# A change to a kernel

A Trainium2 kernel in raw Bass. Each change is traced through the code before it is run; then its result is given, and at the end why.

## The inputs

From the reference program:

~~~python
D_MODEL = 1024
BATCH = 1
SEQ = 512
DEPTH = 1
DEC_BATCH = 8
DEC_SEQ = 1
PAST_LEN = 256
PAGE_SIZE = 128
N_META = 16
MIX_WIDTH = D_MODEL
H_M = 4
D_V_M = MIX_WIDTH // 2 // H_M
D_QK_M = D_V_M // 2
H_DA = 4
D_V_DA = MIX_WIDTH // 2 // H_DA
D_QK_DA = D_V_DA // 2
CHUNK = 128
Q_BLOCK = 128
N_GROUPS = 4
EXPERTS_PER_GROUP = 8
N_EXPERTS = N_GROUPS * EXPERTS_PER_GROUP
TOP_K_IN_GROUP = 2
D_EXPERT = D_MODEL // 4
EPS = 1e-6
FORGET_BIAS = 3.0
PROJ_SIZES = (H_M * D_QK_M, H_M * D_QK_M, H_M * D_V_M, H_M * D_V_M, H_M, H_M,
              H_DA * 2 * D_QK_DA, H_DA * 2 * D_QK_DA, H_DA * D_V_DA)
PROJ_WIDTH = sum(PROJ_SIZES)
kernel_name = 'hymba_mlstm_diffattn_hmoe_step'
~~~

The reference program's inputs, by name, type and shape:

~~~text
x_prompt: float32 [1, 512, 1024]
x_sample: float32 [8, 1, 1024]
cache_k: float32 [1, 20, 128, 4, 128]
cache_v: float32 [1, 20, 128, 4, 128]
state_C: float32 [1, 8, 4, 128, 64]
state_n: float32 [1, 8, 4, 64]
state_m: float32 [1, 8, 4]
page_table: int32 [8, 2]
meta_tokens: float32 [16, 1024]
norm_mix: float32 [1, 1024]
w_in: float32 [1, 1024, 3080]
b_gates: float32 [1, 8]
head_norm_m: float32 [1, 128]
lambda_q1: float32 [1, 64]
lambda_k1: float32 [1, 64]
lambda_q2: float32 [1, 64]
lambda_k2: float32 [1, 64]
head_norm_da: float32 [1, 128]
w_out: float32 [1, 1024, 1024]
norm_ffn: float32 [1, 1024]
w_group: float32 [1, 1024, 4]
b_group: float32 [1, 4]
w_router: float32 [1, 1024, 32]
b_router: float32 [1, 32]
w_gate_e: float32 [1, 32, 1024, 256]
w_up_e: float32 [1, 32, 1024, 256]
w_down_e: float32 [1, 32, 256, 1024]
norm_final: float32 [1024]
~~~

## The kernel

This version passes the check below. Parts that the changes do not touch are left out, as marked.

~~~python
import math
from contextlib import ExitStack
import concourse.bass as bass
from concourse import mybir
D = 1024
SEQ = 512
NMETA = 16
NDEC = 8
PAST = 256
PAGE = 128
NPAGES = PAST // PAGE
NPOOL = 20
H = 4
DQ = 64
DV = 128
NEXP = 32
NGRP = 4
EPG = NEXP // NGRP
DE = 256
KC = D // 128
FC = DE // 128
EPS = 1e-6
LAM_INIT = 0.8 - 0.6 * math.exp(-0.3 * 0)
NT = SEQ // 128
T4 = NT
S0 = 32
N4 = S0 + NDEC
TOK = SEQ + N4
NTILES = NT + 1
SLOTS = 64
PAIRS = NEXP // 2
ASSIGN = 2 * (SEQ + NMETA + NDEC)
XBLOCKS = (ASSIGN - 1) // SLOTS
XPAIRS = (XBLOCKS + 1) // 2 + 1
XBLOCKS = 2 * XPAIRS
XROW = NEXP * SLOTS
DUMP = XROW + XBLOCKS * SLOTS
GROWS = DUMP + 256
SECOND = 1024
assert TOK <= SECOND
NPAIRS = GROWS // 128
NOROW = 1 << 20
NOROOM = 4096
MAXQ = (SEQ + NMETA + NDEC) // SLOTS
STATIC = PAIRS + 1
LASTLY = (T4, 0, 1, 2, 3)
NSETS = 3
EARLY = NSETS
FULL = 10
TURNS = [(n, n) for n in range(FULL + 1)] + [(FULL, PAIRS)] + [(n, n) for n in range(FULL + 1, PAIRS)]
STATIC = len(TURNS)
LAST = {n: i for i, (n, c) in enumerate(TURNS)}
W_COLS = dict(mqk=0, mv=512, mo=1024, gates=1536, dq=1544, dk=2056, dv=2568)
BLOCKS = ["dv", "dq", "dk", "mqk", "mv", "mo", "wo0", "wo1"]
PROJ = BLOCKS[:6]
FEATURE = ("dq", "dk", "mqk")
UNITS = [(j, h) for j in (4, 0, 1, 2, 3) for h in range(H)]
def nrows(j):
    return 128 if j < NT else N4
def col(j):
    return 128 * j
def schedule():
    order = [("xt", 0), ("xt", 1)]
    for m in range(NT):
        order += [("acc", "dv", m)] + ([("xt", m + 2)] if m + 2 < NTILES else [])
    order += [("small", "dv")]
    def block(b):
        items = [("acc", b, m) for m in range(4)] + [("small", b)]
        if b != "dv" and b != "mo":
            items += [("ft", b)]
        if b == "dk":
            items += [("tok", "dk", j) for j in range(NT)]
        if b == "mqk":
            items += [("tok", "mk", j) for j in range(NT)]
        return items
    dk = block("dk")
    order += block("dq") + [("gates",)]
    for m in range(4):
        order += [dk[m], ("decscore", 2 * m), ("decscore", 2 * m + 1)] + ([("rowexp",)] if m == 1 else [])
    order += dk[4:] + [("rows",)]
    mqk, mv, mo = block("mqk"), block("mv"), block("mo")
    back = [("rct",)] + mqk[:1] + [("decsm",)] + mqk[1:] + [("dect",)] + mv[:1] + [("decmix",)] + mv[1:3] + [("decmix2",)]
    back += mv[3:4] + [("decsel",)] + mv[4:] + mo[:2]
    halves = lambda items: [part for i in items for part in ([("pre",) + i[1:], i] if i[0] == "acc" else [i])]
    back = halves(back)
    work = {"pre": 4, "acc": 4, "small": 4, "decmix": 3, "decmix2": 3}
    done, selected = 0, False
    total = sum(work.get(i[0], 1) for i in back)
    whole, normed, prev = [], None, None
    for n, u in enumerate(UNITS):
        if prev:
            order.append(("tp",) + prev)
        order.append(("qk",) + u)
        if normed is not None:
            order.append(("ona", normed))
        while back and (n == len(UNITS) - 1 or done + work.get(back[0][0], 1) / 2 < total * (n + 1) / len(UNITS)):
            done += work.get(back[0][0], 1)
            selected |= back[0][0] == "decsel"
            order.append(back.pop(0))
        if normed is not None:
            order.append(("oa", normed))
            normed = None
        if prev:
            order.append(("pv",) + prev)
            whole += [prev[0]] if prev[1] == H - 1 else []
        if selected and whole and n < len(UNITS) - 1:
            normed = whole.pop(0)
            order.append(("hsa", normed))
        prev = u
    inner = tuple(i[1] for i in order if i[0] == "hsa")
    outer = [j for j in range(NTILES) if j not in inner]
    fill = iter(halves(mo[2:4]) + mo[4:] + [("wa", j, half) for j in range(NT) for half in range(2)] + [("wa", T4, 0)])
    more = lambda: [next(fill)]
    sig = iter([("sig", j, half) for j in range(NTILES) for half in range(2)])
    gate = lambda: [next(sig)]
    norm = lambda kind: [(kind, j) for j in outer]
    order += [("decay", 0)] + more() + [("tp",) + prev, ("mqk_s", 0)] + more() + [("pv",) + prev] + norm("hsa")
    order += [("decay", 1), ("mpa", 0)] + gate() + more() + [("mqk_s", 1)] + norm("ona") + more() + [("mpb", 0), ("decay", 2)]
    order += norm("oa") + gate() + more() + [("mpa", 1)] + gate() + more() + [("mqk_s", 2)] + gate() + more()
    order += [("mpb", 1), ("decay", 3), ("mdec1",)] + more() + [("mpa", 2)] + gate() + more() + [("mqk_s", 3), ("wsk",)] + more()
    order += [("mpb", 2)] + gate() + more() + [("mpa", 3)] + gate() + more() + [("mdec2",), ("mpb", 3)] + more()
    order += [("hs", 0), ("hs", 1)] + gate() + [("on", 0)] + gate() + [("hs", 2), ("on", 1), ("cfin",)] + more()
    order += gate() + [("ot", 0)]
    assert not list(fill) and not list(sig)
    for j in range(NTILES):
        order += [(k, j + d) for k, d in (("hs", 3), ("on", 2), ("ot", 1)) if j + d < NTILES]
        norm = [("rt", j - 1), ("xn", j - 1)] if j else []
        order += norm + [("wo", j, 0)] if j == T4 else [("wo", j, 0)] + norm
        order += [("wo", j, 1)] if j < T4 else []
        order += [("logit", j - 1)] if j else []
        order += [("mdec3",)] if j == 2 else []
    order += [("rt", T4), ("xn", T4), ("logit", T4), ("rank",), ("invert",), ("order",), ("weights",)]
    return order
ORDER = schedule()
def small_bank(b):
    return "a0" if b == "mo" else "t"
def last_half(item):
    return item[0] == "wo" and (item[2] == 1 or item[1] == T4)
def banks_of(item):
    kind = item[0]
    if kind == "xt":
        return ("Sa",) if item[1] % 2 == 0 else ("Sb",)
    if kind == "acc":
        return ("a%d" % (item[2] % 2),)
    if kind in ("wo", "wa"):
        return ("a%d" % item[2],)
    if kind == "small":
        return (small_bank(item[1]),)
    if kind == "tp":
        return ("t", "m") if item[1] < NT else ("m",)
    if kind == "tok":
        return ("pt"[item[2] % 2],)
    if kind == "rt":
        return ("Sb" if item[1] < T4 else "Sa",)
    return {"ot": ("Sa",), "gates": ("t", "p"), "ft": ("p",),
            "rct": ("t",), "decsm": ("t",), "dect": ("p",), "decmix": ("t",), "decmix2": ("p",), "decsel": ("t",), "qk": ("Sa", "Sb"), "pv": ("p",),
            "mqk_s": ("Sa", "Sb"), "mpa": ("t",), "mpb": ("p",), "oa": ("t",), "mdec2": ("t",), "cfin": ("t",),
            "logit": ("t",), "rank": ("p",), "invert": ("t",)}.get(kind, ())
def fillings():
    count, nth = {}, {}
    for item in ORDER:
        for b in banks_of(item):
            region = b.rstrip("2")
            nth[item, b] = count.get(region, 0)
            count[region] = count.get(region, 0) + 1
    return nth, count
NTH, TOTAL = fillings()
NCONST = 15
NFIN = 5
def counted(match, base=0):
    return {item: base + n + 1 for n, item in enumerate(i for i in ORDER if match(i))}
RSQ = counted(lambda i: i[0] in ("hsa", "hs") or last_half(i), NTILES)
SUMS = counted(lambda i: i[0] in ("hsa", "hs"))
NORMED = counted(lambda i: i[0] in ("ona", "on"))
INNER = [i for i in ORDER[:ORDER.index(("decay", 0))] if i[0] == "hsa"]
OFF = [0, 512, 896, 1152]
def build(nc, x_prompt, x_sample, cache_k, cache_v, state_C, state_n, state_m, page_table, meta_tokens,
# ... lines 178 to 182 left out
    ALU, ACT, AX = mybir.AluOpType, mybir.ActivationFunctionType, mybir.AxisListType
    ctx = ExitStack()
    with ctx:
        def sb(name, shape, dt=f32):
            return ctx.enter_context(nc.sbuf_tensor(name, shape, dt))
        def sem(name):
            return ctx.enter_context(nc.semaphore(name))
        def dram(name, shape):
            return nc.dram_tensor(name, shape, f32, kind="Internal").ap()
# ... lines 192 to 199 left out
        XHT = sb("XHT", [128, 2 * NTILES * D + KC * TOK])
        X = XHT[:, 0:NTILES * D].rearrange("p (j d) -> p j d", d=D)
        HO = XHT[:, NTILES * D:2 * NTILES * D].rearrange("p (j d) -> p j d", d=D)
        hT = XHT[:, 2 * NTILES * D:].rearrange("p (k t) -> p k t", t=TOK)
        WS = sb("WS", [128, 18432])
        FT = sb("FT", [128, 12 * TOK])
        DVt = sb("DVt", [128, NTILES, H * DV])
        MVA = sb("MVA", [128, NTILES, H, DV + 1])
        MO = sb("MO", [128, NTILES, H * DV])
        MK = sb("MK", [128, NTILES, H * DQ])
# ... lines 210 to 222 left out
        RC = sb("RC", [128, NTILES, 68])
# ... lines 224 to 252 left out
        mqkT = FT[:, 8 * TOK:12 * TOK].rearrange("p (m t) -> p m t", t=TOK)
        feat = {"dq": dqT, "dk": dkT, "mqk": mqkT}
        hn = [HO[:, 0, :], HO[:, 1, :]]
        tokst = [HO[:, n // 2, 512 * (n % 2):512 * (n % 2) + 512] for n in range(6)]
        blkslot = [WS[:, 4096 * s:4096 * (s + 1)].rearrange("p (k n) -> p k n", n=512) for s in range(3)]
        SC = WS[:, 12288:18432]
        GB = SC[:, 0:H * TOK].rearrange("p (h t) -> p h t", t=TOK)
        WTs = [(SC[:, o:o + 1280], SC[0:NMETA, o + 1280:o + 1280 + TOK]) for o in (2208, 4040)]
        P2 = [SC[:, o:o + 2 * 528].rearrange("p (m s) -> p m s", m=2) for o in (2208, 4040)]
        AT = SC[:, 5096:5096 + 640].rearrange("p (b t) -> p b t", t=128)
        R = SC[:, 4040:4040 + TOK]
# ... lines 264 to 273 left out
        qring = [MVA[:, n, :, :].rearrange("p h d -> p (h d)")[:, 0:512] for n in range(NTILES)] + [kring[4]]
        vring = kring[:4] + [HO[:, n, 0:512] for n in range(4)]
        C0 = WS[:, 8192:8192 + 2048].rearrange("p (b d) -> p b d", d=DQ)
        QB = WS[:, 10240:10240 + 2048].rearrange("p (b d) -> p b d", d=DQ)
        dvflat = DVt[:, :, :].rearrange("p a b -> p (a b)")
        sqd, junk2 = dvflat[:, 0:D], dvflat[:, D:2 * D]
        bank = [ctx.enter_context(nc.psum_tensor("bank%d" % n, [128, 512], f32)) for n in (0, 1)]
        Sps = ctx.enter_context(nc.psum_tensor("scores", [128, 2, 1024], f32))
        pt_, pp_ = (ctx.enter_context(nc.psum_tensor(n, [128, 512], f32)) for n in ("bank_t", "bank_p"))
        PS = {"a0": bank[0], "a1": bank[1], "t": pt_, "p": pp_, "m": Sps[:, 1, 896:1024]}
# ... lines 284 to 307 left out
        q_in = [sem("q_in%d" % n) for n in range(6)]
        vpage_in = [sem("vpage_in%d" % n) for n in range(8)]
        page_used = sem("page_used")
        vpage_used = sem("vpage_used")
        pages_ready, ptab_in = sem("pages_ready"), sem("ptab_in")
        qk64_in = sem("qk64_in")
# ... lines 314 to 347 left out
        XG = [DVt[:, 0:2, :].rearrange("p a b -> p (a b)"), DVt[:, 2:4, :].rearrange("p a b -> p (a b)")]
        mvflat = MVA[:, :, :, :].rearrange("p a b c -> p (a b c)")
        YO = [mvflat[:, 0:D], mvflat[:, D:2 * D]]
        hflat = XHT[:, 2 * NTILES * D:]
        xT = [hflat[:, 2048 + 1024 * s:3072 + 1024 * s].rearrange("p (k t) -> p k t", t=128) for s in range(2)]
        SG = [dvflat[:, 2048 + 256 * s:2304 + 256 * s] for s in range(2)]
        AB = [mvflat[:, 2048 + 256 * s:2304 + 256 * s] for s in range(2)]
# ... lines 355 to 358 left out
        def piece(n):
            at[0] += n
            return moflat[:, at[0] - n:at[0]]
        L = Lt[:, :, :]
# ... lines 363 to 369 left out
        MM = piece(96).bitcast(bf16)
# ... lines 371 to 374 left out
        GONE = piece(NPAIRS)
        CX = piece(32 * MAXQ)
# ... lines 377 to 392 left out
        def onehots(lo, pairs):
            inp = mvscr[:, lo:lo + 640].bitcast(bf16).rearrange("p (n r) -> p n r", r=128)
            hit = mvscr[:, lo + 640:lo + 640 + 10 * pairs].rearrange("p (n a) -> p n a", n=10)
            out = mvscr[:, lo + 640 + 10 * pairs:lo + 640 + 20 * pairs].bitcast(bf16).rearrange("p (n o a) -> p n o a", n=10, o=2)
            return inp, hit, out
        first_onehots = onehots(1100, EARLY)
        later_onehots = onehots(0, NPAIRS - EARLY)
        TE = sb("TE", [1, XBLOCKS + 1], i32)
        TP = nold[0:1, 0, 0:NEXP].bitcast(i32)
        pw = sb("pw", [128, 2, NTILES])
        YG = [WS[:, 2 * D * j:2 * D * (j + 1)].rearrange("p (c d) -> p c d", c=2) for j in range(NTILES)]
        def before(eng, item, b):
            if NTH[item, b]:
                eng.wait_ge(freed[b.rstrip("2")], NTH[item, b])
        def after(eng, item, b):
            eng.wait_ge(filled[b.rstrip("2")], NTH[item, b] + 1)
        def drained(eng, item, b):
            eng.wait_ge(freed[b.rstrip("2")], NTH[item, b] + 1)
        def reuse(eng, done, turns):
            if not (isinstance(turns, int) and turns == 0):
                eng.wait_ge(done, turns)
        def count(kind, *rest):
            n = 0
            for item in ORDER:
                if item[0] == kind:
                    n += 1
                    if item[1:] == rest:
                        return n
        def further_blocks(eng):
            return eng.value_load(TE[0:1, XBLOCKS:XBLOCKS + 1], min_val=0, max_val=XBLOCKS)
        def further(eng, more, pair):
            with eng.If(more > 2):
                with eng.Fori(1, XPAIRS) as i:
                    with eng.If(more > 2 * i):
                        pair(i)
        DEC = [(b, p) for b in range(NDEC) for p in range(NPAGES)]
        UIDX = {u: n for n, u in enumerate(UNITS)}
        block = ctx.enter_context(nc.Block())
        @block.sync
        def _(sp):
# ... lines 433 to 445 left out
            def load_x(j):
                sp.dma_start(X[:, j, :], x_prompt[0, 128 * j:128 * (j + 1), :]).then_inc(x_in[j], 16)
            def load_block(n):
                b = BLOCKS[n]
                if n >= 3:
                    sp.wait_ge(block_used, n - 2)
                src = (w_out[0].rearrange("(k p) n -> p k n", k=KC)[:, :, 512 * int(b[2]):512 * int(b[2]) + 512]
                       if b[:2] == "wo" else
                       w_in[0].rearrange("(p k) n -> p k n", k=KC)[:, :, W_COLS[b]:W_COLS[b] + 512])
                sp.dma_start(blkslot[n % 3], src).then_inc(block_in[n % 3], 16)
            def gate(w, e):
                sp.dma_start(Wgu[w][:, 0], w_gate_e[0, e].rearrange("(p k) n -> p k n", k=KC)).then_inc(gate_in[w // 2], 16)
            def up(w, e):
                sp.dma_start(Wgu[w][:, 1], w_up_e[0, e].rearrange("(p k) n -> p k n", k=KC)).then_inc(up_in[w // 2], 16)
            def down(w, e):
                sp.dma_start(Wdn[w], w_down_e[0, e].rearrange("(p f) n -> p f n", f=FC)).then_inc(dn_in[w // 2], 16)
# ... lines 462 to 475 left out
            for item in ORDER:
# ... lines 477 to 479 left out
                if kind == "small":
# ... lines 481 to 496 left out
                    elif item[1] == "dv":
# ... lines 498 to 502 left out
                        sp.dma_start(v_sample[0, :, 0].rearrange("t h d -> t (h d)"),
                                     DVt[S0:N4, T4, :]).then_inc(v_out, 16)
                    elif item[1] == "mqk":
                        sp.dma_start(dec_mq, MQ4[S0:N4]).then_inc(dm_out, 16)
                        sp.dma_start(dec_mk, MK[S0:N4, T4, :]).then_inc(dm_out, 16)
                elif kind == "decscore" and item[1] + len(qring) < NDEC:
                    b = item[1]
                    sp.wait_ge(page_used, NPAGES * (b + 1))
                    sp.dma_start(qring[b], dec_q[b + len(qring)].partition_broadcast(128)).then_inc(q_in[b], 16)
                elif kind == "tok":
                    name, j = item[1:]
                    if name == "dk":
# ... lines 515 to 522 left out
                elif kind == "rows":
                    sp.wait_ge(g_out, 16)
                    sp.wait_ge(squares, NTILES)
                    sp.dma_start(GB, g_rows.rearrange("h t -> (h t)").partition_broadcast(128)
                                 .rearrange("p (h t) -> p h t", t=TOK)).then_inc(g_in, 16)
                elif kind == "dect":
                    sp.wait_ge(dec_coef, 1)
                    sp.dma_start(dec_ps.rearrange("(r a) -> r a", a=1), Sq[:, PAST:PAST + 1],
# ... lines 531 to 565 left out
                elif kind == "xn":
# ... lines 567 to 571 left out
                    if j == 3:
# ... lines 573 to 575 left out
                        down(3, 3)
                elif kind == "ot" and item[1] == 0:
                    after(sp, ("mpb", H - 1), "p")
                    after(sp, ("wa", T4, 0), "a0")
# ... lines 580 to 582 left out
                elif kind == "cfin":
# ... lines 584 to 587 left out
                    sp.dma_start(gfin, norm_final.partition_broadcast(128)).then_inc(gfin_in, 16)
            sp.wait_ge(block_used, len(BLOCKS))
            gate(2, 2)
            gate(3, 3)
# ... lines 592 to 604 left out
            def next_gate_up(n):
                ids[n] = [sp.value_load(TP[0:1, 2 * n + u:2 * n + u + 1], min_val=0, max_val=NEXP - 1) for u in range(2)]
                sp.wait_ge(gate_filled, LAST[n - NSETS] + 1)
                for u in range(2):
                    gate(2 * (n % NSETS) + u, ids[n][u])
                sp.wait_ge(gu_filled, LAST[n - NSETS] + 1)
                for u in range(2):
                    up(2 * (n % NSETS) + u, ids[n][u])
# ... lines 613 to 627 left out
                def both(load, signal):
                    load(0, ids[0])
                    with sp.If(second > 0):
                        load(1, ids[1])
                    with sp.If(second < 1):
                        sp.nop().then_inc(signal[0], 16)
# ... lines 634 to 642 left out
            for j in range(NT):
                for c in range(2):
                    sp.dma_start(YG[j][:, c], src[128 * j:128 * (j + 1), c]).then_inc((x_back, y_in)[c][j], 16)
            for n, j in enumerate(LASTLY):
                if j < NT:
                    for half in range(2):
# ... lines 649 to 658 left out
        def _(pool):
            steps = [0]
            def link(ins):
                steps[0] += 1
                ins.then_inc(pool_step, 1)
                pool.wait_ge(pool_step, steps[0])
# ... lines 665 to 673 left out
            def decode_masks():
                for m, o in ((mask1, 0), (mask2, 16)):
                    link(pool.memset(m[:, :], 0.0))
                    for g in range(4):
                        link(pool.affine_select(out=m[:, :], in_=m[:, :], compare_op=ALU.not_equal, fill=1.0,
                                                base=-(36 * g + o), pattern=[[-1, H]], channel_multiplier=1))
                link(pool.memset(sel[:, :], 0.0))
                for g in range(4):
                    for h in range(H):
                        link(pool.affine_select(out=sel[:, S0:N4], in_=sel[:, S0:N4], compare_op=ALU.not_equal, fill=1.0,
                                                base=-(32 * g + h), pattern=[[-H, NDEC]], channel_multiplier=1))
                pool.nop().then_inc(sel_made, 1)
            def rsqrt(dst, src, width, wait_sem, wait_val):
                pool.wait_ge(wait_sem, wait_val)
                link(pool.tensor_scalar(dst, src, 1.0 / width, EPS, ALU.mult, ALU.add))
                n = dst.shape[1]
                pool.tensor_tensor(dst, dst, neghalf[0:dst.shape[0], 0:n], ALU.pow).then_inc(rsq, 1)
                roots[0] += 1
                pool.wait_ge(rsq, roots[0])
            for j in range(NTILES):
                n = nrows(j)
                rsqrt(rr[0:n, j:j + 1], ss[0:n, j:j + 1], D, squares, j + 1)
            link(pool.memset(maskneg[:, :], 0.0))
            link(pool.memset(ones[:, :], 1.0))
            link(pool.affine_select(out=maskneg[:, :], in_=maskneg[:, :], compare_op=ALU.is_ge, fill=-1e30,
                                    base=0, pattern=[[-1, 128]], channel_multiplier=1))
            link(pool.affine_select(out=tri[:, :], in_=ones[:, :], compare_op=ALU.is_gt, fill=0.0,
                                    base=0, pattern=[[1, 128]], channel_multiplier=-1))
            link(pool.iota(pidx[:, :], [[0, 1]], base=0, channel_multiplier=1))
            link(pool.iota(iscr[:, 0:8], [[-1, 8]], base=8, channel_multiplier=0))
            link(pool.tensor_copy(kiota[:, :], iscr[:, 0:8]))
            link(pool.iota(iscr[:, 0:MAXQ], [[SLOTS, MAXQ]], base=SLOTS, channel_multiplier=0))
            link(pool.tensor_copy(qiota[:, :], iscr[:, 0:MAXQ]))
            link(pool.iota(iscr[:, 0:32], [[1, 32]], base=0, channel_multiplier=0))
            link(pool.tensor_copy(eidx[:, :], iscr[:, 0:32]))
            link(pool.iota(iscr[:, 0:XBLOCKS], [[1, XBLOCKS]], base=0, channel_multiplier=0))
            link(pool.tensor_copy(xiota[:, :], iscr[0:1, 0:XBLOCKS]))
            link(pool.iota(iscr[:, :], [[1, 128]], base=0, channel_multiplier=0))
            link(pool.tensor_copy(riota[:, :], iscr[:, :]))
            link(pool.iota(iscr[:, 0:NPAIRS], [[128, NPAIRS]], base=0, channel_multiplier=0))
            link(pool.tensor_copy(piota[:, :], iscr[:, 0:NPAIRS]))
            link(pool.iota(iscr[:, 0:2 * NTILES], [[SECOND // 128, 2], [1, NTILES]], base=1, channel_multiplier=0))
            link(pool.tensor_copy(tokf[:, :], iscr[:, 0:2 * NTILES]))
            link(pool.memset(valid[:, 0:NT], 1.0))
            link(pool.memset(valid[:, NT:], 0.0))
            link(pool.memset(valid[0:NMETA, NT:], 1.0))
            link(pool.memset(valid[S0:N4, NT:], 1.0))
            pool.nop().then_inc(const_made, 1)
            def gather(dst, cache, b, p, signal):
                pool.indirect_dma_start(
                    dst, None, cache[0].rearrange("n t h d -> (n t) (h d)"),
                    bass.IndirectOffsetOnAxis(ap=pages[:, b * NPAGES + p:b * NPAGES + p + 1].bitcast(u32), axis=0))\
                    .then_inc(signal, 16)
            pool.wait_ge(pages_ready, 1)
            for n, (b, p) in enumerate(DEC):
                if n >= 4:
                    pool.wait_ge(page_used, n - 3)
                gather(kring[n % 4], cache_k, b, p, page_in[n % 4])
                if n == 3:
                    decode_masks()
            for n, (b, p) in enumerate(DEC):
                if n < 4:
                    pool.wait_ge(page_used, n + 13)
                elif n == 4:
                    pool.wait_ge(tok_out, 16 * 6)
                    pool.wait_ge(rows_exp, 1)
                elif n >= 8:
                    pool.wait_ge(vpage_used, n - 7)
                gather(vring[n % 8], cache_v, b, p, vpage_in[n % 8])
            for item in ORDER:
                kind = item[0]
                if kind == "decay":
                    h = item[1]
                    WT, WTm = WTs[h % 2]
                    pool.wait_ge(decay_made, h + 1)
                    for i in range(NT):
                        blk = WT[:, OFF[i]:OFF[i] + 128]
                        link(pool.affine_select(out=blk, in_=blk, compare_op=ALU.is_ge, fill=0.0, base=0,
                                                pattern=[[1, 128]], channel_multiplier=-1))
                    pool.affine_select(out=WTm[:, 0:NMETA], in_=WTm[:, 0:NMETA], compare_op=ALU.is_ge, fill=0.0, base=0,
                                       pattern=[[1, NMETA]], channel_multiplier=-1).then_inc(decay_masked, 1)
                    pool.wait_ge(decay_masked, h + 1)
                elif kind in ("hsa", "hs"):
                    j = item[1]
                    n = nrows(j)
                    heads = slice(4, 8) if kind == "hsa" else slice(0, 4)
                    rsqrt(rr8[0:n, j, heads], ss8[0:n, j, heads], DV, sums_ready, SUMS[item])
                elif last_half(item):
                    j = item[1]
                    n = nrows(j)
                    rsqrt(rr[0:n, 5 + j:6 + j], ss[0:n, 5 + j:6 + j], D, squares, NTILES + j + 1)
            pool.wait_ge(ids_ready, 1)
            pool.wait_ge(xrow_out, 16 * NTILES)
            def fetch(i):
                s = i % 2
                c = TURNS[i][1]
                if i >= EARLY:
                    pool.wait_ge(ids_ready, 2)
                if i >= 2:
                    pool.wait_ge(xt_filled, i - 1)
                pool.indirect_dma_start(XG[s], None, tok_rows,
                                        bass.IndirectOffsetOnAxis(ap=slot_ids[:, c, 0:1].bitcast(u32), axis=0),
                                        bounds_check=TOK - 1, oob_is_err=False).then_inc(xg_in[s], 16)
            def store(i):
                s = i % 2
                c = TURNS[i][1]
                pool.wait_ge(y0, i + 1)
                pool.wait_ge(y1, i + 1)
                pool.indirect_dma_start(out_rows, bass.IndirectOffsetOnAxis(ap=slot_ids[:, c, 1:2].bitcast(u32), axis=0),
                                        YO[s], None, bounds_check=2 * SECOND - 1, oob_is_err=False).then_inc(y_out[s], 16)
            for i in range(3):
                fetch(i)
# ... lines 786 to 798 left out
            def further_pair(i):
# ... lines 800 to 802 left out
                pool.indirect_dma_start(XG[0], None, tok_rows,
                                        bass.IndirectOffsetOnAxis(ap=row_ids[:, :].bitcast(u32), axis=0),
                                        bounds_check=TOK - 1, oob_is_err=False).then_inc(xg_in[0], 16)
                pool.wait_ge(y0, y_due)
                pool.wait_ge(y1, y_due)
# ... lines 808 to 811 left out
                pool.indirect_dma_start(out_rows, bass.IndirectOffsetOnAxis(ap=out_ids[:, :].bitcast(u32), axis=0),
                                        YO[0], None, bounds_check=2 * SECOND - 1, oob_is_err=False).then_inc(y_out[0], 16)
                pool.wait_ge(y_out[0], out_due)
                pool.reg_add(out_due, out_due, 16)
            more = further_blocks(pool)
            further(pool, more, further_pair)
            pool.nop().then_inc(all_out, 1)
            for k, j in enumerate(LASTLY):
                n = nrows(j)
                rsqrt(rr[0:n, 10 + j:11 + j], ss[0:n, 10 + j:11 + j], D, fsq, k + 1)
        @block.scalar
        def _(act):
            steps = [0]
            def link(ins):
                steps[0] += 1
                ins.then_inc(act_step, 1)
                act.wait_ge(act_step, steps[0])
# ... lines 829 to 841 left out
            def copy(dst, src, scale=1.0):
                return act.activation(dst, src, ACT.Copy, scale=scale)
            for item in ORDER:
                kind = item[0]
                if kind == "gates":
# ... lines 847 to 856 left out
                    act.activation(rE[:, :], rE[:, :], ACT.Ln, bias=1.0).then_inc(rows_ln, 1)
                elif kind == "acc":
                    b, m = item[1:]
                    after(act, item, "a%d" % (m % 2))
                    src = PS["a%d" % (m % 2)]
                    if b in FEATURE:
                        scale = DQ ** -0.5 if b == "dq" or (b == "mqk" and m >= 2) else 1.0
                        ins = copy(feat[b][:, m, 0:512], src[:, :], scale)
                    elif b == "dv":
                        ins = copy(DVt[:, m, :], src[:, :])
                    elif b == "mv":
                        if m == 0:
                            act.wait_ge(page_used, len(DEC))
                        ins = copy(MVA[:, m, :, 0:DV], src[:, :].rearrange("p (h d) -> p h d", d=DV))
                    else:
                        if m == 0:
                            after(act, ("decsel",), "t")
                        ins = act.activation(MO[:, m, :], src[:, :], ACT.Exp, scale=-1.0)
                    ins.then_inc(freed["a%d" % (m % 2)], 1)
                elif kind == "small":
                    b = item[1]
                    r = small_bank(b)
                    after(act, item, r)
                    for u in range(2):
# ... lines 881 to 884 left out
                        elif b == "dk":
                            ins = copy(tokst[1][0:N4, cols], src)
                        elif b == "mqk":
                            ins = copy(MK[0:N4, T4, :], src, DQ ** -0.5) if u else copy(MQ4, src)
                        elif b == "dv":
                            ins = copy(DVt[0:N4, T4, cols], src)
                        elif b == "mv":
                            ins = copy(MVA[0:N4, T4, 2 * u:2 * u + 2, 0:DV], src.rearrange("p (h d) -> p h d", d=DV))
                        else:
                            ins = act.activation(MO[0:N4, T4, cols], src, ACT.Exp, scale=-1.0)
                    ins.then_inc(freed[r], 1)
                elif kind == "ft":
                    b = item[1]
                    after(act, item, "p")
                    src = PS["p"][:, 0:4 * N4].rearrange("p (m t) -> p m t", t=N4)
                    copy(vT4[:, :, :] if b == "mv" else feat[b][:, :, 512:TOK], src).then_inc(freed["p"], 1)
                elif kind == "tok":
                    name, j = item[1:]
                    r = "pt"[j % 2]
# ... lines 904 to 909 left out
                elif kind == "rowexp":
# ... lines 911 to 915 left out
                    act.activation(lam[:, 2:4], lam[:, 0:2], ACT.Exp).then_inc(lam_exp, 1)
                elif kind == "rct":
                    after(act, item, "t")
                    copy(RC[:, 0:NT, :], PS["t"][:, 0:NT * 68].rearrange("p (j r) -> p j r", r=68))
                    copy(RC[0:N4, T4, :], PS["t"][0:N4, NT * 68:NTILES * 68]).then_inc(freed["t"], 1)
                elif kind == "decsm":
                    act.wait_ge(dec_max, 1)
                    act.activation(Sq[:, 0:PAST + 1], Sq[:, 0:PAST + 1], ACT.Exp, bias=dcol[:, 1:2],
                                   accum_out=dcol[:, 2:3]).then_inc(dec_exp, 1)
                elif kind == "qk":
# ... lines 926 to 930 left out
                    P = P2[u % 2]
# ... lines 932 to 944 left out
                elif kind == "pv":
# ... lines 946 to 953 left out
                    act.activation(HO[0:n, j, 512 + DV * h:512 + DV * (h + 1)], PS["p"][0:n, 0:DV], ACT.Copy,
                                   scale=rsum[0:n, UIDX[j, h]:UIDX[j, h] + 1]).then_inc(freed["p"], 1)
                elif kind == "decay":
                    h = item[1]
                    WT, WTm = WTs[h % 2]
# ... lines 959 to 972 left out
                elif kind == "cfin":
                    after(act, item, "t")
                    copy(cfin, PS["t"][:, 0:H * DQ].rearrange("p (h d) -> p h d", d=DQ))
                    copy(nfin, PS["t"][0:1, 256:512]).then_inc(freed["t"], 1)
                elif kind in ("hsa", "hs"):
                    j = item[1]
                    n = nrows(j)
                    if SUMS[item] > 1:
                        act.wait_ge(sums_ready, SUMS[item] - 1)
                    if kind == "hsa":
                        drained(act, ("pv", j, H - 1), "p")
                        drained(act, ("decsel",), "t")
                        after(act, ("decmix2",), "p")
                    else:
# ... lines 987 to 1024 left out
            def first_half(i):
                s = i % 2
                act.wait_ge(dn_filled, i + 1)
                if i >= 2:
                    act.wait_ge(y_out[s], 16 * (i // 2))
                copy(YO[s][:, 0:512], Sps[:, 0, 0:512]).then_inc(y0, 1)
# ... lines 1031 to 1042 left out
            def further_pair(i):
                act.wait_ge(gu_filled, i + STATIC)
                act.activation(SG[0], PS["p"][:, 0:DE], ACT.Silu).then_inc(silu_done, 1)
                act.wait_ge(at_filled, i + STATIC)
                copy(aT[0], Sps[:, 1, 512:768].rearrange("p (f t) -> p f t", t=128)).then_inc(at_evac, 1)
                act.wait_ge(dn_filled, i + STATIC)
                copy(YO[0][:, 0:512], Sps[:, 0, 0:512]).then_inc(y0, 1)
# ... lines 1050 to 1060 left out
        def _(dve):
            v = nc.vector
            steps = [0]
            def link(ins):
                steps[0] += 1
                ins.then_inc(dve_step, 1)
                dve.wait_ge(dve_step, steps[0])
# ... lines 1068 to 1087 left out
            def tbanks(item):
                if banks_of(item) == ("a0", "a1"):
                    return [("a0", bank[0]), ("a1", bank[1])]
                b = banks_of(item)[0]
                return [(b, Sps[:, b == "Sb", 0:512]), (None, Sps[:, b == "Sb", 512:1024])]
# ... lines 1093 to 1164 left out
            def mask_products(b, m, dst):
                dve.wait_ge(sel_made, 1)
                after(dve, item, b)
                v.tensor_tensor(dst.rearrange("p (h d) -> p h d", d=DV), PS[b][:, :].rearrange("p (h d) -> p h d", d=DV),
                                m[:, :, None].to_broadcast([128, H, DV]), ALU.mult).then_inc(freed[b], 1)
# ... lines 1170 to 1183 left out
            def rows_found(pairs):
                n = pairs.stop - pairs.start
                tile, row = PS["t"][:, 0:n], PS["t"][:, n:2 * n]
                gone = GONE[:, pairs]
                link(v.tensor_scalar(gone, tile, 0.0, float(NOROW), ALU.is_equal, ALU.mult))
                link(v.scalar_tensor_tensor(gone, tile, 128.0, gone, ALU.mult, ALU.add))
                link(v.tensor_tensor(slot_ids[:, pairs, 1], gone, row, ALU.add))
                return v.tensor_scalar(slot_ids[:, pairs, 0], slot_ids[:, pairs, 1], NOROW | SECOND - 1, None, ALU.bitwise_and)
            for item in ORDER:
# ... lines 1193 to 1244 left out
                elif kind == "decscore":
# ... lines 1246 to 1254 left out
                    if b == NDEC - 1:
                        dve.wait_ge(page_used, len(DEC))
                        link(v.memset(MVA[:, :, :, DV:DV + 1], 1.0))
                elif kind == "decsm":
# ... lines 1259 to 1288 left out
                elif kind == "qk":
# ... lines 1290 to 1294 left out
                    P = P2[u % 2]
# ... lines 1296 to 1317 left out
                elif kind in ("mpa", "mpb"):
                    h = item[1]
                    if item == ("mpa", 0):
                        dve.wait_ge(sums_ready, len(INNER))
                    b = "t" if kind == "mpa" else "p"
                    after(dve, item, b)
# ... lines 1324 to 1341 left out
                elif kind in ("ona", "on"):
                    j = item[1]
                    n = nrows(j)
                    att = kind == "ona"
                    dve.wait_ge(rsq, RSQ["hsa" if att else "hs", j])
                    ho = HO[0:n, j, 512:1024] if att else HO[0:n, j, 0:512]
                    hd = ho.rearrange("p (u d) -> p u d", d=DV)
# ... lines 1349 to 1391 left out
                    def first(onehot, vals, best, width, tmp):
                        bw = lambda a: a[:, :, None].to_broadcast([128, NTILES, width])
                        link(v.tensor_tensor(tmp, vals, bw(best), ALU.is_equal))
                        link(v.tensor_tensor(tmp, tmp, kiota[:, None, 0:width].to_broadcast([128, NTILES, width]), ALU.mult))
                        link(v.tensor_reduce(key, tmp, AX.X, ALU.max))
                        link(v.tensor_tensor(onehot, tmp, bw(key), ALU.is_equal))
# ... lines 1398 to 1505 left out
            def late_rows():
                gsum, ex, p1 = c5[1], c5[5], c5[7]
                dve.wait_ge(gexp, 2)
                link(v.tensor_reduce(gsum, Gx, AX.X, ALU.add))
                link(v.tensor_scalar(p1, ex, 1.0, None, ALU.add))
                link(v.tensor_tensor(p1, p1, gsum, ALU.mult))
                link(v.reciprocal(pw[:, 0, :], p1))
                link(v.tensor_tensor(pw[:, 1, :], pw[:, 0, :], ex, ALU.mult))
                dve.wait_ge(late_filled, 1)
                rows_found(slice(EARLY, NPAIRS)).then_inc(ids_ready, 1)
            def rows_in(dst):
                for half in range(2):
                    ins = v.tensor_tensor(dst[:, 4 * half:4 * half + 4, :],
                                          bank[half][:, :].rearrange("p (k t) -> p k t", t=128),
                                          gffn[:, 4 * half:4 * half + 4, None].to_broadcast([128, 4, 128]), ALU.mult)
                return ins
            def rows_of(i):
                s = i % 2
                dve.wait_ge(xt_filled, i + 1)
                if i >= 2:
                    dve.wait_ge(gu_filled, i - 1)
                rows_in(xT[s]).then_inc(xt_evac, 1)
            def second_half(i):
                s = i % 2
                dve.wait_ge(dn_filled, i + 1)
                if i >= 2:
                    dve.wait_ge(y_out[s], 16 * (i // 2))
                v.tensor_copy(YO[s][:, 512:1024], Sps[:, 0, 512:1024]).then_inc(y1, 1)
            def finish(k):
                j = LASTLY[k]
                r = slice(0, 128) if j < NT else slice(S0, N4)
                dve.wait_ge(rsq, 4 * NTILES + k + 1)
                if k == 0:
                    dve.wait_ge(gfin_in, 16)
                for c in ((slice(0, D),) if j == T4 else (slice(0, 512), slice(512, D))):
                    v.scalar_tensor_tensor(X[r, j, c], X[r, j, c], rr[r, 10 + j:11 + j], gfin[r, c],
                                           ALU.mult, ALU.mult).then_inc(yfin, 1)
# ... lines 1543 to 1556 left out
            def further_pair(i):
                dve.wait_ge(xt_filled, i + STATIC)
                rows_in(xT[0]).then_inc(xt_evac, 1)
                dve.wait_ge(silu_done, i + STATIC)
                v.tensor_tensor(AB[0], SG[0], PS["p"][:, DE:2 * DE], ALU.mult).then_inc(act_done, 1)
                dve.wait_ge(dn_filled, i + STATIC)
                v.tensor_copy(YO[0][:, 512:1024], Sps[:, 0, 512:1024]).then_inc(y1, 1)
# ... lines 1564 to 1582 left out
        def _(pe):
            def transpose_rows(rows, item, j):
                n = nrows(j)
                names = banks_of(item)
                for half in range(2):
                    b = names[min(half, len(names) - 1)]
                    if half == 0 or len(names) == 2:
                        before(pe, item, b)
                    dst = bank[half][:, :] if len(names) == 2 else Sps[:, b == "Sb", 512 * half:512 * half + 512]
                    for k in range(4):
                        mm = pe.transpose(dst[:, 128 * k:128 * k + n], rows[0:n, 4 * half + k:D:KC], ident[0:n, 0:n])
                    if len(names) == 2 or half == 1:
                        mm.then_inc(filled[b], 1)
            def find_rows(buffers, pairs):
                in_onehot, _, pair_onehot = buffers
                for n in range(10):
                    mm = pe.matmul(PS["t"][:, 0:2 * pairs], in_onehot[:, n, :],
                                   pair_onehot[:, n].rearrange("p o a -> p (o a)"), start=(n == 0), stop=(n == 9))
                return mm
            def mix_values(dst, rows):
                before(pe, item, dst)
                for b in rows:
                    for p in range(NPAGES):
                        n = b * NPAGES + p
                        pe.wait_ge(vpage_in[n % 8], 16 * (n // 8 + 1))
                        mm = pe.matmul(PS[dst][32 * (b % 4):32 * (b % 4) + 32, :], Wd[:, p, :], vring[n % 8],
                                       start=(p == 0), stop=(p == NPAGES - 1))
                    if b % 4 < 3:
                        mm.then_inc(vpage_used, 2)
                    else:
                        mm.then_inc(filled[dst], 1)
                        after(pe, item, dst)
                        pe.nop().then_inc(vpage_used, 2)
            for item in ORDER:
                kind = item[0]
# ... lines 1618 to 1700 left out
                elif kind == "decsm":
                    pe.wait_ge(page_used, len(DEC))
                    before(pe, item, "t")
                    for p in range(NPAGES):
# ... lines 1705 to 1744 left out
                elif kind == "tp":
                    j, h = item[1:]
                    n = 128 if j < NT else NMETA
                    P = P2[UIDX[j, h] % 2]
# ... lines 1749 to 1813 left out
                elif kind == "oa":
                    j = item[1]
                    n = nrows(j)
                    pe.wait_ge(ho_ready, NORMED["ona", j])
                    before(pe, item, "t")
                    for k in range(4):
# ... lines 1820 to 1900 left out
            def rows_out(src):
                for k in range(KC):
                    mm = pe.transpose(bank[k // 4][:, 128 * (k % 4):128 * (k % 4) + 128], src[:, k:D:KC], ident[:, :])
                return mm
            def gate_up(gu, rows, w, due):
                for g, (loaded, done) in enumerate(((gate_in, gate_filled), (up_in, gu_filled))):
                    pe.wait_ge(loaded[w // 2], due)
                    for k in range(KC):
                        for u in range(2):
                            mm = pe.matmul(gu[64 * u:64 * u + 64, DE * g:DE * g + DE], rows[:, k, 64 * u:64 * u + 64],
                                           Wgu[w + u][:, g, k, :], start=(k == 0), stop=(k == KC - 1))
                    mm.then_inc(done, 1)
            def turned(src):
                for f in range(FC):
                    mm = pe.transpose(Sps[:, 1, 512 + 128 * f:640 + 128 * f], src[:, f:DE:FC], ident[:, :])
                return mm
            def down(act_t, w):
                for half in range(2):
                    for f in range(FC):
                        for u in range(2):
                            mm = pe.matmul(Sps[64 * u:64 * u + 64, 0, 512 * half:512 * half + 512],
                                           act_t[:, f, 64 * u:64 * u + 64],
                                           Wdn[w + u][:, f, 512 * half:512 * half + 512],
                                           start=(f == 0), stop=(f == FC - 1))
                return mm
            def xt(i):
                pe.wait_ge(xg_in[i % 2], 16 * (i // 2) + 16)
                if i:
                    pe.wait_ge(xt_evac, i)
                rows_out(XG[i % 2]).then_inc(xt_filled, 1)
            def dn(i):
                n = TURNS[i][0]
                w = 2 * (n % NSETS)
                pe.wait_ge(at_evac, i + 1)
                if i:
                    pe.wait_ge(y0, i)
                    pe.wait_ge(y1, i)
                pe.wait_ge(dn_in[n % NSETS], 32 * (n // NSETS) + 32)
                down(aT[i % 2], w).then_inc(dn_filled, 1)
# ... lines 1940 to 1963 left out
            def further_pair(i):
                pe.wait_ge(xg_in[0], 16 * i + 16 * ((STATIC + 1) // 2))
                rows_out(XG[0]).then_inc(xt_filled, 1)
                pe.wait_ge(xt_evac, i + STATIC)
                gate_up(PS["p"], xT[0], 0, 32 * i + 32 * ((PAIRS + NSETS - 1) // NSETS))
                pe.wait_ge(act_done, i + STATIC)
                turned(AB[0]).then_inc(at_filled, 1)
                pe.wait_ge(at_evac, i + STATIC)
                pe.wait_ge(dn_in[0], 32 * i + 32 * ((PAIRS + NSETS - 1) // NSETS))
                down(aT[0], 0).then_inc(dn_filled, 1)
# ... lines 1974 to 1977 left out
_INS = ["x_prompt", "x_sample", "cache_k", "cache_v", "state_C", "state_n", "state_m", "page_table", "meta_tokens",
# ... lines 1979 to 1981 left out
_OUTS = [(1, SEQ, D), (NDEC, 1, D), (1, 1, NMETA + SEQ, H, 2 * DQ), (1, 1, NMETA + SEQ, H, DV), (1, 1, H, DV, DQ),
         (1, 1, H, DQ), (1, 1, H), (1, NDEC, 1, H, 2 * DQ), (1, NDEC, 1, H, DV), (1, NDEC, H, DV, DQ),
         (1, NDEC, H, DQ), (1, NDEC, H)]
def kernel(**inputs):
# ... lines 1986 to 1990 left out
    for name in _INS:
        a = _np.ascontiguousarray(inputs[name])
        arrays["in_" + name] = a
        args.append(nc.dram_tensor("in_" + name, a.shape, mybir.dt.from_np(a.dtype), kind="ExternalInput").ap())
    for i, shape in enumerate(_OUTS):
        args.append(nc.dram_tensor("out_%d" % i, shape, mybir.dt.float32, kind="ExternalOutput").ap())
# ... lines 1997 to 2000 left out
~~~

## The check

Each version is built for the chip and then run in the instruction-level simulator with its race detector on. The run must end, and the outputs must be finite and agree with the reference within bounds. A version can fail by a data race, a semaphore race, a deadlock, NaN or inf, wrong values, a read of memory that it has not written, or a refusal by the build. The simulator fills memory that was never written with NaN and refuses most reads of bytes that still belong to an earlier tile.

## Change 1, to the kernel above

~~~diff
--- before.py
+++ after.py
@@ -79,34 +79,34 @@
         order += [dk[m], ("decscore", 2 * m), ("decscore", 2 * m + 1)] + ([("rowexp",)] if m == 1 else [])
     order += dk[4:] + [("rows",)]
     mqk, mv, mo = block("mqk"), block("mv"), block("mo")
-    back = [("rct",)] + mqk[:1] + [("decsm",)] + mqk[1:] + [("dect",)] + mv[:1] + [("decmix",)] + mv[1:3] + [("decmix2",)]
-    back += mv[3:4] + [("decsel",)] + mv[4:] + mo[:2]
     halves = lambda items: [part for i in items for part in ([("pre",) + i[1:], i] if i[0] == "acc" else [i])]
-    back = halves(back)
-    work = {"pre": 4, "acc": 4, "small": 4, "decmix": 3, "decmix2": 3}
-    done, selected = 0, False
-    total = sum(work.get(i[0], 1) for i in back)
-    whole, normed, prev = [], None, None
-    for n, u in enumerate(UNITS):
+    a, b, c = halves(mqk[:4]), halves(mv[:4]), halves(mo[:2])
+    small = {m[4][1]: [m[4]] for m in (mqk, mv)}
+    ft = {m[5][1]: [m[5]] for m in (mqk, mv)}
+    tok = [[i] for i in mqk[6:]]
+    beside = [[("rct",)] + a[:1], a[1:2] + [("decsm",)], a[2:3], a[3:4], a[4:5], a[5:6], a[6:7], a[7:] + small["mqk"],
+              b[:1] + ft["mqk"] + tok[0], b[1:2] + tok[1] + tok[2], b[2:3] + tok[3] + [("dect",)], b[3:4],
+              [("decmix",)] + b[4:5], b[5:6], [("decmix2",)] + b[6:7], b[7:] + [("decsel",)],
+              c[:1] + small["mv"], c[1:2] + ft["mv"], c[2:3], c[3:]]
+    whole, summed, normed, prev = [], None, None, None
+    for u, work in zip(UNITS, beside):
         if prev:
             order.append(("tp",) + prev)
         order.append(("qk",) + u)
-        if normed is not None:
-            order.append(("ona", normed))
-        while back and (n == len(UNITS) - 1 or done + work.get(back[0][0], 1) / 2 < total * (n + 1) / len(UNITS)):
-            done += work.get(back[0][0], 1)
-            selected |= back[0][0] == "decsel"
-            order.append(back.pop(0))
+        if summed is not None:
+            order.append(("ona", summed))
+        order += work
         if normed is not None:
             order.append(("oa", normed))
-            normed = None
+        normed, summed = summed, None
         if prev:
             order.append(("pv",) + prev)
             whole += [prev[0]] if prev[1] == H - 1 else []
-        if selected and whole and n < len(UNITS) - 1:
-            normed = whole.pop(0)
-            order.append(("hsa", normed))
+        if ("decsel",) in order and whole and u != UNITS[-1]:
+            summed = whole.pop(0)
+            order.append(("hsa", summed))
         prev = u
+    order += [("oa", normed)] if normed is not None else []
     inner = tuple(i[1] for i in order if i[0] == "hsa")
     outer = [j for j in range(NTILES) if j not in inner]
     fill = iter(halves(mo[2:4]) + mo[4:] + [("wa", j, half) for j in range(NT) for half in range(2)] + [("wa", T4, 0)])
~~~

### Trace

1. Hunk by hunk. There is one hunk, inside `schedule()`.
   - The flat list `back`, with the `work` weights, `done`, `selected` and `total`, goes away.
   - `a`, `b`, `c`, `small`, `ft`, `tok` and a 20-entry table `beside` replace it. They touch the order of items on banks a0, a1, t and p.
   - `normed` becomes `summed` then `normed`, so `oa` comes one unit later than `ona`. This touches bank t and `ho_ready`.
   - A trailing `("oa", normed)` is added before `inner` is formed. No engine code, buffer, semaphore or shape is edited.

2. Is every item still issued exactly once?
   - `mqk` is four acc, small, ft and four tok. `mv` is four acc, small, ft. `mo` is four acc and small.
   - `a` and `b` have 8 entries each. `c` is `halves(mo[:2])`, 4 entries.
   - Rows 0 to 7 of `beside` use a0..a7, rct, decsm and small mqk. Rows 8 to 11 use b0..b3, ft mqk, the four tok and dect. Rows 12 to 15 use b4..b7, decmix, decmix2 and decsel. Rows 16 to 19 use c0..c3, small mv and ft mv.
   - There are 20 rows against 20 `UNITS`, so `zip` drops nothing. `mo[2:4]` and `mo[4:]` still feed `fill`, whose `assert` sees the same count. The parameter `b` of `block` is its own name, so the new local does not disturb it.

3. Which items move? By the old weights `total` is 104, 5.2 a unit.
   - rct and pre mqk0 stay in unit 0. acc mqk0 and decsm stay in unit 1.
   - pre mqk2 moves from unit 3 to 4. Small mqk moves from 6 to 7.
   - dect moves from 8 to 10, decmix from 10 to 12, decmix2 from 13 to 14.
   - decsel is at unit 15 in both: the old test is 82.5 < 83.2 at n = 15.
   - Relative swaps: pre mv0 precedes ft mqk; acc mv0 and pre mv1 precede dect; acc mv1 precedes decmix; pre mo0 precedes small mv, and acc mo0 precedes ft mv.

4. Run the `hsa` bookkeeping.
   - At unit 15 `whole` is [4, 0, 1], and `hsa 4` is appended.
   - Unit 16: `ona 4`; `normed` was None, so no oa; `normed, summed = summed, None` gives normed = 4. After pv (2,2) no new tile joins; then `hsa 0`.
   - A correction on the tile lists: tile 2's last pv is issued when prev is (2,3), which is unit 16 itself, so `whole` there is [0, 1, 2] before the pop.
   - Unit 17: `ona 0`, `oa 4`, `hsa 1`. Unit 18: `ona 1`, `oa 0`, `hsa 2`. Unit 19: `ona 2`, `oa 1`, no hsa. After the loop: `oa 2`.
   - `inner` is (4, 0, 1, 2) and `outer` is [3], as the old order gives. `INNER` has 4 entries, `RSQ`, `SUMS` and `NORMED` keep their sequence, and `dve.wait_ge(sums_ready, len(INNER))` still waits for 4.

5. Can `ona` of the next tile damage what the delayed `oa` reads? `ona` takes `HO[0:n, j, 512:1024]`, a separate tile j each time, and PE's `oa` waits `ho_ready` at `NORMED["ona", j]`. The retained tail already puts `on 2` ahead of `ot 1` through the same DVE branch. The printed operands are per tile, so an `ona` in between does not share bytes. The lines between are left out.

6. Do the bank counts follow the new order? `NTH` and `TOTAL` come from `fillings()` over the new `ORDER`. `before` waits for all earlier freeings of the bank, `after` for the right filling. In unit 17 bank t sees tp, then oa 4; ft mv is on p ahead of pv. Unit 18's tp on t waits the freeing of oa 4. After unit 19, `oa 2` waits likewise, and tp (3,3) after `decay 0` waits for its freeing. Each filling waits for the previous freeing, so increments from ACT and DVE to one `freed` cannot stand in for each other.

7. Does splitting a projection over units break an accumulation? `pre` returns no bank, and acc holds the one filling. Between pre mv0 (a0, unit 8) and acc mv0 (unit 9) come ft mqk on p, tok 0 on p, pv on p, tp on t and m, and qk on Sa and Sb. None touches a0. pre mo0 opens a0 in unit 16; small mv uses t, because `small_bank` gives a0 only to "mo". The Trainium skill states that `first_mm` clears bits only in its own 2 KiB bank, so an open group in a0 survives starts in p and t. The split holds.

8. Can weights be overwritten, or awaited in a cycle? mqk, mv, mo are blocks 3, 4, 5 in slots 0, 1, 2. `load_block` waits `block_used, n - 2`: mo waits 3, meaning dv, dq, dk; wo0 waits 4. mqk's last use, small mqk, is still ahead of every finishing use of mv, and small mo is last of mo, so counted uses finish in block order. pre mo0 ahead of small mv needs mo loaded, which depends on dk only. The place where sync calls `load_block(5)` is left out; with three slots the wait on dk places no need on small mv.

9. Buffers with two uses.
   - ACT's mv0 copy into MVA, now before dect, replaces the `qring` bytes. `act.wait_ge(page_used, len(DEC))` orders it after all 16 score pages, and dect is not among the printed readers of qring.
   - MO: `after(act, ("decsel",), "t")` at mo m == 0 covers unit 17, after decsel in unit 15. For this to be a backward wait decsel must precede acc mo0, and it does.
   - Value pages: pool's gather n ≥ 8 waits `vpage_used, n - 7`. decmix raises it 2 a row up to 8, allowing n = 15; decmix2 follows. Delaying decmix from unit 10 to 12 only delays the pool, whose next item is `hsa 4`.
   - R at `SC[:, 4040:...]` overlaps `P2[1]`. rct remains in unit 0, ahead of unit 1's scores, so this ordering is untouched.

10. Does any wait now point forward in the order, which would stall an in-order queue? ACT's hsa waits for pv (j, 3), decsel and decmix2: all before unit 15's end. DVE's `ona` waits for the rsq of an earlier hsa. `oa` waits for an earlier `ona`. tok mk 0..3 in units 8 to 10 follow acc mqk 3 in unit 7. dect in unit 10 precedes decmix in unit 12, and decmix2 (14) precedes decsel (15). No forward wait appears in the printed lines.

11. Weighing. Nothing was found that fails on the printed lines. The riskiest new access is the delayed `oa` in bank t, interleaved with tp; `before(pe, item, "t")` with recomputed `NTH`, and `pe.wait_ge(ho_ready, NORMED["ona", j])`, close it. What remains is an unprinted buffer reuse that leaned on decmix or dect coming earlier. The forecast is a pass.

Verdict before the run: it passes the check (chance of passing: 86 in 100).

### Result

The version passed the check.

## Why change 1 passed

A near version deadlocked:

~~~text
DeadlockException: Deadlock detected!
simulate(): machine quiescent with 15 timeline(s) still parked — deadlock:
  Core 0: ACT waits for DVE, DVE waits for ACT.
  The program has branches, so an instruction said to be still to come may never run.
  Core 0: ACT is stuck at I-1686 (EventSemaphore, just before kernel.py:1002): freed_t (Sem111) is 13 and must be >= 26. DVE I-2544 (TensorTensor, kernel.py:1172) would add 1, but comes 33 instructions after I-2486, where DVE is stuck; 33 more instructions would add to it.
[cut]
~~~

From that version to this one:

~~~diff
--- before.py
+++ after.py
@@ -103,8 +103,6 @@
             order.append(("pv",) + prev)
             whole += [prev[0]] if prev[1] == H - 1 else []
-        ready = [j for j in whole if j != T4 or ("decsel",) in order]
-        if ready and u != UNITS[-1]:
-            summed = ready[0]
-            whole.remove(summed)
+        if ("decsel",) in order and whole and u != UNITS[-1]:
+            summed = whole.pop(0)
             order.append(("hsa", summed))
         prev = u
@@ -734,5 +732,5 @@
                 if n == 3:
                     decode_masks()
-            for n, (b, p) in enumerate(DEC[:8]):
+            for n, (b, p) in enumerate(DEC):
                 if n < 4:
                     pool.wait_ge(page_used, n + 13)
@@ -740,12 +738,10 @@
                     pool.wait_ge(tok_out, 16 * 6)
                     pool.wait_ge(rows_exp, 1)
-                gather(vring[n], cache_v, b, p, vpage_in[n])
+                elif n >= 8:
+                    pool.wait_ge(vpage_used, n - 7)
+                gather(vring[n % 8], cache_v, b, p, vpage_in[n % 8])
             for item in ORDER:
                 kind = item[0]
-                if kind == "decmix":
-                    for n, (b, p) in enumerate(DEC[8:]):
-                        pool.wait_ge(vpage_used, n + 1)
-                        gather(vring[n], cache_v, b, p, vpage_in[n])
-                elif kind == "decay":
+                if kind == "decay":
                     h = item[1]
                     WT, WTm = WTs[h % 2]
~~~

The easiest place to break is when `hsa` is issued. ACT's `hsa` branch runs `drained(act, ("decsel",), "t")` for every tile, so an `hsa` ahead of `decsel` parks ACT's in-order stream on a freeing that needs ACT's own later work. The change keeps this right with `if ("decsel",) in order and whole and u != UNITS[-1]`, which replaces `selected`.

The near version required `decsel` only for `T4`. It also had the pool gather the last eight value pages at `decmix`; the printed part of the message does not name the pool. Tile 0 completes at unit 8, so `hsa 0` went in there. The message fits. Bank t has been filled 13 times by then: small dv, small dq, gates, small dk, two dk `tok`, rct, decsm, small mqk, and four `tp`. `decsel` would be filling 26: the 13, two mk `tok`, seven `tp`, decmix, two early `oa` and itself. ACT waits for 26 and sees 13. The DVE TensorTensor named next is likely decmix's product in `mask_products`; DVE is parked earlier, waiting for ACT. What DVE awaits there is not printed.

In the passing order no `oa` precedes `decsel`. It is filling 24, issued in unit 15 before `hsa 4`, so the wait points back. The rule comes from the code's issue order and the message. Bank counts are recomputed from `ORDER`, so the moved `oa` keeps its turn on t.

The trace in hindsight. The forecast was right. Step 10 decided it, with step 4: `hsa` follows `decsel`, which the near version's deadlock shows is needed. Step 10's "all before unit 15's end" is false for tiles 2 and 3: pv (2,3) is issued in unit 16, still before `hsa 2` in unit 18, and pv (3,3) comes after the loop, just ahead of `hsa 3`. Step 4's "After pv (2,2) no new tile joins" is false for unit 16, where pv (2,3) adds tile 2; the same step then gives the right list, [0, 1, 2]. The other counts hold, 104 and the unit moves among them. Steps 5, 8 and 9 rested partly on left-out lines (DVE's `ona`, the `load_block` calls, readers of reused buffers); the pass settles those doubts for this run in the simulator. On a chip: not run.

To carry over. When a generated schedule moves an item, check each wait that its branch makes on every engine, conditional or not, and confirm that the awaited item still comes earlier in the order; here `hsa` must follow `decsel` for every tile.
